# A change to a kernel

A Trainium2 kernel in Tile. Each change is traced through the code before it is run; then its result is given, and at the end why.

## The inputs

From the reference program:

~~~python
D_MODEL = 2048
BATCH = 1
SEQ = 256
DEPTH = 1
HEAD_DIM = 64
N_Q_HEADS = 16
N_KV_HEADS = 2
GQA_GROUP = N_Q_HEADS // N_KV_HEADS
ATTN_WIDTH = N_Q_HEADS * HEAD_DIM
KV_WIDTH = N_KV_HEADS * HEAD_DIM
WINDOW = 128
BLOCK = 128
MIX_WIDTH = D_MODEL
CONV_WIDTH = MIX_WIDTH - ATTN_WIDTH
CONV_GROUP_SIZE = 64
N_CONV_GROUPS = CONV_WIDTH // CONV_GROUP_SIZE
CONV_KERNEL = 31
IN_WIDTH = ATTN_WIDTH + 2 * KV_WIDTH + 2 * CONV_WIDTH
D_FF = 5632
LN_EPS = 1e-5
DEEPNORM_ALPHA = (2.0 * DEPTH) ** 0.25
DEEPNORM_BETA = (8.0 * DEPTH) ** -0.25
ATTN_SCALE = 1.0 / math.sqrt(HEAD_DIM)
kernel_name = "hymba_swa_sink_conformer_conv_macaron_deepnorm"
_drawn_inputs = setup_inputs
def setup_inputs(seed: int = 0) -> dict:
    key = jax.random.key(seed)
    ks = jax.random.split(key, 24)
    L = DEPTH
    nrm = lambda k, shape, s: jax.random.normal(k, shape, jnp.float32) * s
    gain = lambda k, n: 1.0 + nrm(k, (L, n), 0.02)
    return {
        "x": nrm(ks[0], (BATCH, SEQ, D_MODEL), 1.0),
        "ffn1_w_gate": nrm(ks[1], (L, D_MODEL, D_FF), D_MODEL ** -0.5),
        "ffn1_w_up": nrm(ks[2], (L, D_MODEL, D_FF), D_MODEL ** -0.5),
        "ffn1_w_down": nrm(ks[3], (L, D_FF, D_MODEL), D_FF ** -0.5 * DEEPNORM_BETA),
        "ln1_g": gain(ks[4], D_MODEL),
        "ln1_b": nrm(ks[5], (L, D_MODEL), 0.02),
        "w_in": nrm(ks[6], (L, D_MODEL, IN_WIDTH), D_MODEL ** -0.5),
        "b_in": nrm(ks[7], (L, IN_WIDTH), 0.02),
        "attn_sinks": nrm(ks[8], (L, N_Q_HEADS), 0.5),
        "conv_dw_w": nrm(ks[9], (L, CONV_KERNEL, CONV_WIDTH), CONV_KERNEL ** -0.5),
        "conv_dw_b": nrm(ks[10], (L, CONV_WIDTH), 0.02),
        "conv_ln_g": gain(ks[11], CONV_WIDTH),
        "conv_ln_b": nrm(ks[12], (L, CONV_WIDTH), 0.02),
        "w_out": nrm(ks[13], (L, MIX_WIDTH, D_MODEL), MIX_WIDTH ** -0.5 * DEEPNORM_BETA),
        "b_out": nrm(ks[14], (L, D_MODEL), 0.02),
        "ln2_g": gain(ks[15], D_MODEL),
        "ln2_b": nrm(ks[16], (L, D_MODEL), 0.02),
        "ffn2_w_gate": nrm(ks[17], (L, D_MODEL, D_FF), D_MODEL ** -0.5),
        "ffn2_w_up": nrm(ks[18], (L, D_MODEL, D_FF), D_MODEL ** -0.5),
        "ffn2_w_down": nrm(ks[19], (L, D_FF, D_MODEL), D_FF ** -0.5 * DEEPNORM_BETA),
        "ln3_g": gain(ks[20], D_MODEL),
        "ln3_b": nrm(ks[21], (L, D_MODEL), 0.02),
    }
def setup_inputs(seed=0):
    import zlib
    import numpy as np
    out = dict(_drawn_inputs(seed))
    spreads = {}
    factors = {'ln1_g': 2.81,
     'b_in': 6.866,
     'attn_sinks': 48.72,
     'conv_dw_b': 6.252,
     'conv_ln_g': 102.507,
     'conv_ln_b': 102.192,
     'b_out': 29.601,
     'ln2_g': 2.712,
     'ln2_b': 2.874,
     'ln3_g': 23.669,
     'ln3_b': 22.844,
     'ln1_b': 5.714}
    for name, (base, spread) in spreads.items():
        noise = np.random.default_rng([zlib.crc32(name.encode()), seed]).standard_normal(out[name].shape)
        drawn = base * np.exp(spread * noise) if base else spread * noise
        out[name] = __import__('jax').numpy.asarray(drawn.astype(out[name].dtype))
    for name, factor in factors.items():
        out[name] = (out[name] * factor).astype(out[name].dtype)
    return out
~~~

## The kernel

This version passes the check below.

~~~python
import math
from contextlib import ExitStack
import concourse.bass as bass
import concourse.tile as tile
from concourse import mybir
from concourse._compat import with_exitstack
from concourse.masks import make_identity
F32 = mybir.dt.float32
F32R = mybir.dt.float32r
BF16 = mybir.dt.bfloat16
I32 = mybir.dt.int32
AF = mybir.ActivationFunctionType
ALU = mybir.AluOpType
AX = mybir.AxisListType
PSUM = bass.MemoryType.PSUM
P = 128
D = 2048
S = 256
DFF = 5632
KT = D // P
JT = DFF // P
JA = 24
JG = 2
NC_ = D // 512
HD = 64
NT = 8
CK = 31
ALPHA = 2.0 ** 0.25
SCALE = 1.0 / math.sqrt(HD)
EPS = 1e-5
NEG = -1e30
RSQRT_SEED = float(0x5F3759DF)
RAW_BUFS = 4
RING = 8
LEAD = 7
SKEW = 6
BC = 6
ORDER = "ccqqccqqccqqcc"
CAP = 1.6
CONV_AT = (1, 3, 1)
HB = 5
FINE = 2
POOL_FIRST = (2, 3)
POOL_SPLITS = range(8, 76)
ZB = 5
LN_AT = (
    {0: "z0 z1 z2 z3", 5: "t0 t1 | s0 s1", 6: "l t2 t3 | s2", 7: "l | s3", 8: "l", 9: "l"},
    {0: "z0 z1", 1: "l", 2: "l z2 z3", 3: "w", 6: "t0 t1 | s0", 7: "l t2 t3 | s1", 8: "l | s2", 9: "l | s3", 10: "l"},
)
ATT = (1, 1, 2, 2, 4, 6, 7)
ENGINES = {getattr(mybir.EngineType, e) for e in ("PE", "DVE", "Activation", "Pool", "SP")}
class Steps:
    def __init__(self, nc, pool, sources, pooled, xT, x_raw, xcat):
        self.nc, self.pool, self.sources, self.pooled = nc, pool, sources, pooled
        self.xT, self.x_raw, self.xcat = xT, x_raw, xcat
        self.loaded = self.open = self.whole = self.done = self.used = self.now = 0
        self.jobs, self.ready = [], {}
        self.later, self.background, self.backlog = [], None, 0.0
        self.most = 2 * len(sources)
    def get_x(self, k0, nk):
        k = slice(k0, k0 + nk)
        self.nc.sync.dma_start(self.x_raw[:, k], self.xT[:, k, :])
        self.jobs.append((None, self.x_raw[:, k], self.xcat[:, k]))
    def get(self, raw, n, at, width):
        src = self.sources[n // 2][:, (n % 2) * 1024 + at : (n % 2) * 1024 + at + width]
        self.nc.sync.dma_start(raw[:, at : at + width], src)
        self.jobs.append((n, raw[:, at : at + width], at))
    def load(self):
        while self.open < RAW_BUFS and self.loaded < 2 * len(self.sources):
            n = self.loaded
            self.loaded += 1
            self.open += 1
            raw = self.pool.tile([P, 1024], F32, tag="raw", name=f"raw{n}", bufs=RAW_BUFS)
            pieces = 2 if n < FINE else 1
            for q in range(pieces):
                if n < KT // 2:
                    self.get_x(2 * n + q, 2 // pieces)
                self.get(raw, n, q * 512, 1024 // pieces)
            self.jobs.append(("free", None, None))
    def split(self):
        nc = self.nc
        n, raw, at = self.jobs.pop(0)
        if n is None:
            nc.scalar.copy(at[:, :, 0, :], raw)
            nc.vector.tensor_tensor(out=at[:, :, 1, :], in0=raw, in1=at[:, :, 0, :].bitcast(F32), op=ALU.subtract)
        else:
            if n not in self.ready:
                self.ready[n] = [
                    self.pool.tile([P, 1024], F32R, tag=t, name=f"{t}{n}", bufs=RING) for t in ("hi", "lo")
                ]
            cols = slice(at, at + raw.shape[1])
            hi, lo = (t[:, cols] for t in self.ready[n])
            nc.scalar.copy(hi, raw)
            eng = nc.gpsimd if n in self.pooled else nc.vector
            eng.tensor_tensor(out=lo, in0=raw, in1=hi.bitcast(F32), op=ALU.subtract)
            if eng is nc.vector:
                self.vector(1.16, 1.3)
            if cols.stop == 1024:
                self.whole = n + 1
        while self.jobs and self.jobs[0][0] == "free":
            self.jobs.pop(0)
            self.open -= 1
            self.load()
    def ahead(self, most):
        while most > 0 and self.jobs:
            n = self.jobs[0][0]
            if n is not None and n >= min(self.used + LEAD, self.done + RING, self.most):
                break
            self.split()
            most -= 1
    def take(self):
        n = self.used
        self.used += 1
        while n >= self.whole:
            self.split()
        return self.ready.pop(n)
    def release(self):
        self.done += 1
    def until(self, n=None):
        self.most = 2 * len(self.sources) if n is None else self.used + n
    def at(self, delay, work, after=False):
        self.later.append((self.now + delay, after, work))
    def vector(self, us, ready=0.0):
        self.backlog = max(self.backlog, ready) + us
    def tensor(self, us):
        self.backlog = max(0.0, self.backlog - us)
    def tick(self, us):
        self.tensor(us)
        if self.background is not None:
            self.background()
    def step(self, us=2.6):
        self.now += 1
        self.tensor(us)
        for after in (False, True):
            due = [x for x in self.later if x[0] <= self.now and x[1] == after]
            self.later = [x for x in self.later if not (x[0] <= self.now and x[1] == after)]
            for x in due:
                x[2]()
            if not after:
                self.ahead(2)
        if self.background is not None:
            self.background()
@with_exitstack
def hybrid_layer(
    ctx: ExitStack, tc: tile.TileContext, xT, x, wu1, wd1, win, wout, wu2, wd2,
    rows, ln_cols, b_in, b_tok, sinks, cw, cpar, out,
):
    nc = tc.nc
    const = ctx.enter_context(tc.tile_pool(name="const", bufs=1))
    small = ctx.enter_context(tc.tile_pool(name="small", bufs=4))
    wpool = ctx.enter_context(tc.tile_pool(name="wpool", bufs=1))
    act = ctx.enter_context(tc.tile_pool(name="act", bufs=1))
    psA = ctx.enter_context(tc.tile_pool(name="psA", bufs=2, space=PSUM))
    psB = ctx.enter_context(tc.tile_pool(name="psB", bufs=4, space=PSUM))
    xcat = act.tile([P, KT, 2, S], F32R, tag="xcat", name="xcat0")
    sources = []
    def add_ffn(wu, wd):
        for j0, j1 in ((0, JA), (JA, JT)):
            for g in range(j0 // JG, j1 // JG):
                sources.extend(wu[g, q] for q in range(4))
            for c in range(NC_):
                sources.extend(wd[c, g] for g in range(j0 // 4, j1 // 4))
    add_ffn(wu1, wd1)
    first = 2 * len(sources)
    sources.extend(win[i] for i in range(26))
    for half in (0, 1):
        for c in range(NC_):
            sources.extend(wout[c, 2 * half + g] for g in range(2))
    second = 2 * len(sources)
    add_ffn(wu2, wd2)
    pooled = {first + i for i in POOL_SPLITS}
    for n in (first, second):
        pooled |= {n + i for i in POOL_FIRST}
    xt = act.tile([P, 2, D], F32, tag="xt", name="xt")
    st = Steps(nc, wpool, sources, pooled, xT, xt.rearrange("p b (k n) -> p (b k) n", n=S), xcat)
    st.load()
    ident = const.tile([P, P], F32, name="ident")
    make_identity(nc, ident)
    ident_b = const.tile([P, P], BF16, name="ident_b")
    nc.gpsimd.tensor_copy(ident_b, ident)
    mask = const.tile([P, 3 * P], BF16, name="mask")
    nc.gpsimd.memset(mask, 0.0)
    for lo_, base, mult, step in ((0, 0, 1, -1), (P, -1, -1, 1), (2 * P, 0, 1, -1)):
        nc.gpsimd.affine_select(
            out=mask[:, lo_ : lo_ + P], in_=mask[:, lo_ : lo_ + P], compare_op=ALU.is_ge,
            fill=NEG, base=base, pattern=[[step, P]], channel_multiplier=mult,
        )
    bias = const.tile([P, 26], F32, name="bias")
    cw_sb = const.tile([P, NT, CK], F32, name="cw_sb")
    cp_sb = const.tile([P, 3, NT], F32, name="cp_sb")
    psink = const.tile([P, NT, 2, 2], F32, name="psink")
    nsink = const.tile([P, NT, 2, 2], F32, name="nsink")
    def load_constants():
        nc.sync.dma_start(bias, b_in)
        nc.sync.dma_start(cw_sb, cw)
        nc.sync.dma_start(cp_sb, cpar)
        nc.sync.dma_start(
            psink, sinks.rearrange("t b h -> (t b h)").partition_broadcast(P).rearrange("p (t b h) -> p t b h", t=NT, b=2)
        )
        nc.gpsimd.tensor_scalar(out=nsink, in0=psink, scalar1=-1.0, scalar2=None, op0=ALU.mult)
        nc.gpsimd.tensor_scalar(out=bias[:, 18:], in0=bias[:, 18:], scalar1=0.5, scalar2=None, op0=ALU.mult)
        nc.gpsimd.tensor_scalar(out=cw_sb, in0=cw_sb, scalar1=0.5, scalar2=None, op0=ALU.mult)
    def load_tokens(b):
        nc.sync.dma_start(xt[:, b], x[b * P : (b + 1) * P, :])
        st.at(4, lambda: nc.scalar.mul(xt[:, b], xt[:, b], ALPHA))
    def row_chunk(r, c, name):
        t = act.tile([P, 512], F32, tag="bc", name=name, bufs=BC)
        nc.sync.dma_start(t, rows[r, c * 512 : (c + 1) * 512].partition_broadcast(P))
        return t
    waiting = []
    def settle():
        if waiting:
            waiting.pop(0)()
    def evacuate(ps, b, c, factor, stats, stay=False):
        x_ = xt[:, b, c * 512 : (c + 1) * 512]
        y = ps if stay else x_
        nc.vector.scalar_tensor_tensor(out=y, in0=ps, scalar=factor, in1=x_, op0=ALU.mult, op1=ALU.add)
        st.vector(0.66, 0.3)
        if stats is not None:
            settle()
            nc.vector.bn_stats(out=stats[b][:, c, :], in_=y)
    def new_stats(name):
        return [small.tile([P, NC_, 6], F32, tag=f"st{b}", name=f"{name}{b}", bufs=1) for b in range(2)]
    def rsqrt(var, y, between=()):
        v = small.tile([P, 1], F32, tag="rs_v", name="rs_v")
        w = small.tile([P, 1], F32, tag="rs_w", name="rs_w")
        t = small.tile([P, 1], F32, tag="rs_t", name="rs_t")
        nc.vector.tensor_scalar(out=v, in0=var, scalar1=EPS, scalar2=None, op0=ALU.add)
        nc.vector.tensor_scalar(
            out=y.bitcast(I32), in0=v.bitcast(I32), scalar1=-0.5, scalar2=RSQRT_SEED,
            op0=ALU.mult, op1=ALU.add,
        )
        nc.vector.tensor_scalar(out=w, in0=v, scalar1=-0.5, scalar2=None, op0=ALU.mult)
        for _ in range(3):
            if between:
                between.pop(0)()
            nc.vector.tensor_scalar(out=t, in0=y, scalar1=y, scalar2=w, op0=ALU.mult, op1=ALU.mult)
            nc.vector.tensor_scalar(out=y, in0=t, scalar1=1.5, scalar2=y, op0=ALU.add, op1=ALU.mult)
    def norm_to_features(b, stats, par, gcol, xc):
        mv, r = par[:, b, 0:2], par[:, b, 2:3]
        zs, tps = {}, []
        def turn(c):
            if c % 2 == 0:
                tps.append(psA.tile([P, 2, 4, P], F32, tag="gu", name=f"tp{b}_{c}"))
            tp = tps[c // 2][:, c % 2]
            for k in range(4):
                nc.tensor.transpose(tp[:, k], zs[c][:, k * P : (k + 1) * P], ident)
        def scale(c):
            tp = tps[c // 2][:, c % 2]
            k4, cols = slice(4 * c, 4 * c + 4), slice(b * P, (b + 1) * P)
            full = zs[c].rearrange("p (k n) -> p k n", k=4)
            for k in range(4):
                g, be = (lnp[:, gcol + n, 4 * c + k : 4 * c + k + 1] for n in range(2))
                nc.scalar.activation(full[:, k], tp[:, k], AF.Identity, scale=g, bias=be)
            nc.scalar.copy(xc[:, k4, 0, cols], full)
            waiting.append(lambda: nc.vector.tensor_tensor(
                out=xc[:, k4, 1, cols], in0=full, in1=xc[:, k4, 0, cols].bitcast(F32), op=ALU.subtract
            ))
        def centre(c):
            zs[c] = act.tile([P, 512], F32, tag="z", name=f"z{b}_{c}", bufs=ZB)
            nc.vector.scalar_tensor_tensor(
                out=zs[c], in0=xt[:, b, c * 512 : (c + 1) * 512], scalar=mv[:, 0:1],
                in1=rp.to_broadcast([P, 512]), op0=ALU.subtract, op1=ALU.mult,
            )
        parts = {"z": centre, "t": turn, "s": scale, "l": lambda c: settle(), "w": lambda c: st.until()}
        if b == 0:
            st.until(SKEW)
        nc.vector.bn_aggr(out=mv, in_=stats[b].rearrange("p c s -> p (c s)"))
        rsqrt(mv[:, 1:2], r, waiting)
        rp = psB.tile([P, 512], F32, tag="acc", name=f"rp{b}")[:, 0:1]
        nc.vector.tensor_copy(rp, r)
        for at, plan in LN_AT[b].items():
            for late, names in enumerate(plan.split("|")):
                for name in names.split():
                    work = lambda part=parts[name[0]], c=int(name[1:] or 0): part(c)
                    work() if at == 0 else st.at(at, work, late == 1)
    def residuals(par, row, more, eng, start, every):
        def scale():
            for b in range(2):
                nc.vector.tensor_scalar(
                    out=par[:, b, 3:4], in0=par[:, b, 2:3], scalar1=ALPHA, scalar2=None, op0=ALU.mult
                )
        st.at(start, scale)
        for c in range(NC_):
            at = start + 1 + c * every
            def get(c=c, at=at):
                g, be = row_chunk(row, c, f"rg{row}_{c}"), row_chunk(row + 1, c, f"rb{row}_{c}")
                bo = row_chunk(more, c, f"ro{row}_{c}") if more is not None else None
                ys = [xt[:, b, c * 512 : (c + 1) * 512] for b in range(2)]
                work = [lambda: nc.scalar.mul(be, be, ALPHA)]
                if more is not None:
                    work.append(lambda: eng.tensor_tensor(out=be, in0=be, in1=bo, op=ALU.add))
                for b in range(2):
                    work.append(lambda b=b: nc.vector.tensor_scalar(
                        out=ys[b], in0=ys[b], scalar1=par[:, b, 0:1], scalar2=par[:, b, 3:4],
                        op0=ALU.subtract, op1=ALU.mult,
                    ))
                    work.append(lambda b=b: eng.tensor_tensor(out=ys[b], in0=ys[b], in1=g, op=ALU.mult))
                    work.append(lambda b=b: eng.tensor_tensor(out=ys[b], in0=ys[b], in1=be, op=ALU.add))
                for n, x_ in enumerate(work):
                    st.at(5 + n, x_, True)
            st.at(at, get, True)
    def norm_to_rows(b, stats, par, gb, store, kept):
        mv, r = par[:, b, 0:2], par[:, b, 2:3]
        ys = [xt[:, b, c * 512 : (c + 1) * 512] for c in range(NC_)]
        ins = [kept.get((b, c), ys[c]) for c in range(NC_)]
        nc.vector.bn_aggr(out=mv, in_=stats[b].rearrange("p c s -> p (c s)"))
        def scaled(c):
            nc.vector.scalar_tensor_tensor(
                out=ins[c], in0=ins[c], scalar=mv[:, 0:1], in1=gb[c][0], op0=ALU.subtract, op1=ALU.mult
            )
        if b == 0:
            scaled(0)
            rsqrt(mv[:, 1:2], r, [lambda c=c: scaled(c) for c in range(1, NC_)])
        else:
            nc.vector.tensor_scalar(out=par[:, b, 3:4], in0=mv[:, 0:1], scalar1=-1.0, scalar2=None, op0=ALU.mult)
            nc.scalar.activation(ys[0], ys[0], AF.Identity, bias=par[:, b, 3:4])
            nc.gpsimd.tensor_tensor(out=ys[0], in0=ys[0], in1=gb[0][0], op=ALU.mult)
            rsqrt(mv[:, 1:2], r, [lambda c=c: scaled(c) for c in (1, 2)])
            nc.scalar.mul(ys[0], ys[0], r)
            nc.gpsimd.tensor_tensor(out=ys[0], in0=ys[0], in1=gb[0][1], op=ALU.add)
        for c in range(NC_) if b == 0 else (1, 2, 0, 3):
            if b == 1 and c == 3:
                scaled(3)
            if b == 0 or c > 0:
                nc.vector.scalar_tensor_tensor(
                    out=ys[c], in0=ins[c], scalar=r, in1=gb[c][1], op0=ALU.mult, op1=ALU.add
                )
            store(b, c, ys[c])
    def mm3(ps, s_hi, s_lo, m_hi, m_lo, start, stop):
        nc.tensor.matmul(ps, s_hi, m_hi, start=start, stop=False)
        nc.tensor.matmul(ps, s_hi, m_lo, start=False, stop=False)
        nc.tensor.matmul(ps, s_lo, m_hi, start=False, stop=stop)
    def token_mm(ps, lhs, k0, t, nk, b, w):
        for q in range(2):
            k = 2 * t + q
            at = (slice(None), k0 + k, slice(b * P, (b + 1) * P))
            n = slice(q * 512, (q + 1) * 512)
            mm3(ps, lhs[0][at], lhs[1][at], w[0][:, n], w[1][:, n], k == 0, k == nk - 1)
    def token_mm_part(ps, lhs, t, nk, b, w, low):
        for q in range(2):
            k = 2 * t + q
            at = (slice(None), k, slice(b * P, (b + 1) * P))
            n = slice(q * 512, (q + 1) * 512)
            if low:
                nc.tensor.matmul(ps, lhs[1][at], w[0][:, n], start=False, stop=k == nk - 1)
            else:
                nc.tensor.matmul(ps, lhs[0][at], w[0][:, n], start=k == 0, stop=False)
                nc.tensor.matmul(ps, lhs[0][at], w[1][:, n], start=False, stop=False)
    def token_group(xc, skew):
        lhs = (xc[:, :, 0, :], xc[:, :, 1, :])
        ps = [psB.tile([P, 512], F32, tag="acc", name=f"grp{b}") for b in range(2)]
        held = []
        for b in range(2 if skew else 0):
            for t in range(skew):
                if b == 0:
                    held.append(st.take())
                token_mm_part(ps[b], lhs, t, KT, b, held[t], False)
                if t > 0:
                    token_mm_part(ps[b], lhs, t - 1, KT, b, held[t - 1], True)
                    if b == 1:
                        st.release()
                if t == skew - 1:
                    token_mm_part(ps[b], lhs, t, KT, b, held[t], True)
                    if b == 1:
                        st.release()
                st.step()
        for t in range(skew, KT // 2):
            w = st.take()
            for b in range(2):
                token_mm(ps[b], lhs, 0, t, KT, b, w)
            st.release()
            st.step()
        return ps
    def tokens_by_pairs(lhs, k0, nk, factor):
        half = nk // 2
        for c in range(NC_):
            sums = [psB.tile([P, 512], F32, tag="acc", name=f"acc{b}") for b in range(2)]
            for t in range(0, half, 2):
                pair = []
                for b in range(2):
                    for n in range(2):
                        if b == 0:
                            pair.append(st.take())
                        token_mm(sums[b], lhs, k0, t + n, nk, b, pair[n])
                        if b == 1:
                            st.release()
                        if n == 0:
                            st.tick(1.36)
                    if t == half - 2:
                        evacuate(sums[b], b, c, factor, None)
                    st.step(1.36)
    def tokens_by(lhs, k0, nk, factor, stats, finish, kept=None):
        half = nk // 2
        order = [(c, t) for c in range(NC_) for t in range(half)]
        skew = SKEW if finish is not None else 0
        held, sums = [], {}
        for n, (c, t) in enumerate(order):
            if t == 0:
                sums[c] = [psB.tile([P, 512], F32, tag="acc", name="acc0")]
                if kept is not None and c in (1, 2):
                    sums[c].append(psA.tile([P, 2, 512], F32, tag="gu", name="acc1")[:, 0])
                else:
                    sums[c].append(psB.tile([P, 512], F32, tag="acc", name="acc1"))
                if kept is not None and c > 0:
                    kept[1, c] = sums[c][1]
            w = st.take()
            token_mm(sums[c][0], lhs, k0, t, nk, 0, w)
            if t == half - 1:
                evacuate(sums[c][0], 0, c, factor, stats)
            if n >= len(order) - skew:
                held.append((c, t, w))
            else:
                token_mm(sums[c][1], lhs, k0, t, nk, 1, w)
                st.release()
            if t == half - 1 and not held:
                evacuate(sums[c][1], 1, c, factor, stats, kept is not None and c > 0)
            if n == len(order) - 1 and skew:
                finish(0)
            st.step()
        for n, (c, t, w) in enumerate(held):
            token_mm(sums[c][1], lhs, k0, t, nk, 1, w)
            st.release()
            if t == half - 1:
                evacuate(sums[c][1], 1, c, factor, stats, kept is not None and c > 0)
            if n == skew - 1:
                finish(1)
            st.step()
    def ffn(xc, tag, skew, begun, prepare, finish, kept=None):
        with tc.tile_pool(name=f"ffn{tag}", bufs=2) as pool:
            for part, (j0, j1) in enumerate(((0, JA), (JA, JT))):
                n = j1 - j0
                hh = pool.tile([P, JA, S], F32R, tag="hh", name=f"hh{part}", bufs=1)
                hl = pool.tile([P, JA, S], F32R, tag="hl", name=f"hl{part}", bufs=1)
                for j in range(0, n, JG):
                    first = part == 0 and j == 0
                    ps = token_group(xc, skew if first else 0)
                    ht = pool.tile([P, 2, JG * P], F32, tag="ht", name="ht")
                    hf = pool.tile([P, JG, S], F32, tag="hf", name="hf")
                    def swiglu(ps=ps, ht=ht):
                        for b in range(2):
                            sl = pool.tile([P, JG * P], F32, tag="sl", name="sl")
                            nc.scalar.activation(sl, ps[b][:, : JG * P], AF.Silu)
                            nc.vector.tensor_tensor(out=ht[:, b], in0=sl, in1=ps[b][:, JG * P :], op=ALU.mult)
                    def turn(f, ht=ht, hf=hf):
                        for t in range(4):
                            src = ht[32 * t : 32 * t + 32].rearrange("p b (j f n) -> p f b j n", j=JG, n=32)
                            dst = hf[32 * f : 32 * f + 32].rearrange("p j (b t n) -> p t b j n", b=2, n=32)
                            nc.vector.transpose(dst[:, t], src[:, f])
                    def split(j=j, hf=hf, hh=hh, hl=hl):
                        js = slice(j, j + JG)
                        nc.scalar.copy(hh[:, js], hf)
                        nc.vector.tensor_tensor(out=hl[:, js], in0=hf, in1=hh[:, js].bitcast(F32), op=ALU.subtract)
                    swiglu()
                    for f in range(4):
                        st.at(1 + f, lambda f=f, turn=turn: turn(f), True)
                    st.at(5, split, True)
                    if first:
                        begun()
                if part == 1:
                    prepare(pool)
                stats = new_stats(f"st{tag}") if part == 1 else None
                tokens_by((hh, hl), 0, n, 0.5, stats, (lambda b: finish(b, stats)) if part == 1 else None,
                          kept if part == 1 else None)
    def params(name):
        return small.tile([P, 2, 4], F32, tag=name, name=name, bufs=1)
    lnp = const.tile([P, 4, KT], F32, name="lnp")
    const.tile([P, 8], F32, name="fill")
    def begun1():
        load_constants()
        nc.sync.dma_start(lnp, ln_cols)
        for b in range(2):
            st.at(8 + 4 * b, lambda b=b: load_tokens(b))
    x1 = act.tile([P, KT, 2, S], F32R, tag="xcat", name="xcat1")
    par1, par2, par3 = params("par1"), params("par2"), params("par3")
    ffn(xcat, "1", 0, begun1, lambda pool: None, lambda b, s: norm_to_features(b, s, par1, 0, x1))
    x2 = mixer(tc, nc, locals())
    rows3, kept = [], {}
    def prepare3(pool):
        for c in range(NC_):
            g = pool.tile([P, 512], F32, tag="g3", name=f"g3{c}", bufs=NC_)
            nc.sync.dma_start(g, rows[5, c * 512 : (c + 1) * 512].partition_broadcast(P))
            rows3.append((g, row_chunk(6, c, f"b3{c}")))
    def store(b, c, y):
        nc.sync.dma_start(out[b * P : (b + 1) * P, c * 512 : (c + 1) * 512], y)
    ffn(
        x2, "2", SKEW, lambda: residuals(par2, 3, None, nc.vector, 4, 6), prepare3,
        lambda b, s: norm_to_rows(b, s, par3, rows3, store, kept), kept,
    )
def mixer(tc, nc, env):
    act, small, psA, psB, st = env["act"], env["small"], env["psA"], env["psB"], env["st"]
    xt, x1, mm3, tokens_by = env["xt"], env["x1"], env["mm3"], env["tokens_by"]
    bias, cw_sb, cp_sb, nsink, psink = (env[k] for k in ("bias", "cw_sb", "cp_sb", "nsink", "psink"))
    ident, ident_b, mask = env["ident"], env["ident_b"], env["mask"]
    blk = [slice(b * P, (b + 1) * P) for b in range(2)]
    with tc.tile_pool(name="mix", bufs=1) as pool:
        mh = pool.tile([P, 2 * NT, S], F32R, name="mh")
        ml = pool.tile([P, 2 * NT, S], F32R, name="ml")
        cv = pool.tile([P, NT, S], F32, name="cv")
        bk = act.tile([P, 512], F32, tag="bc", name="bk", bufs=BC)
        nc.sync.dma_start(bk, env["b_tok"].partition_broadcast(P))
        grp = env["token_group"](x1, SKEW)
        kvq = pool.tile([P, 2, 512], F32, name="kvq")
        kT = pool.tile([P, S], F32, name="kT")
        qTs = {t: pool.tile([P, S], F32, tag="qT", name="qT", bufs=3) for t in range(2)}
        v = [kvq[:, b, P : 2 * P] for b in range(2)]
        for b in range(2):
            nc.vector.tensor_tensor(out=kvq[:, b], in0=grp[b], in1=bk, op=ALU.add)
        def turn_first():
            tq = psA.tile([P, 2, 512], F32, tag="gu", name="tq")
            for b in range(2):
                for n, col in enumerate((0, 2, 3)):
                    nc.tensor.transpose(
                        tq[:, n // 2, (n % 2) * S + b * P : (n % 2) * S + (b + 1) * P],
                        kvq[:, b, col * P : (col + 1) * P], ident,
                    )
            nc.scalar.copy(kT, tq[:, 0, :S])
            nc.scalar.copy(qTs[0], tq[:, 0, S:])
            nc.scalar.copy(qTs[1], tq[:, 1, :S])
            st.at(1, lambda: attend(0))
            st.at(4, lambda: attend(1))
        st.at(1, turn_first)
        env["residuals"](env["par1"], 0, 2, nc.gpsimd, 3, 8)
        def features(ps):
            for half in range(2):
                w = st.take()
                for q in range(8):
                    k = 8 * half + q
                    n = slice(q * P, (q + 1) * P)
                    mm3(ps, w[0][:, n], w[1][:, n], x1[:, k, 0, :], x1[:, k, 1, :], k == 0, k == KT - 1)
                    if q == 3:
                        st.tick(1.44)
                st.release()
                if half == 0:
                    st.step(1.44)
        hcs = [pool.tile([P, CK - 1 + S], F32, name=f"hc{i}") for i in range(HB)]
        for hc in hcs:
            nc.gpsimd.memset(hc[:, : CK - 1], 0.0)
        lanes, todo = [[], []], []
        def start(lane):
            i, hc = todo.pop(0)
            acc = psB.tile([P, 512], F32, tag="acc", name="conv")[:, :S]
            lane.extend(lambda k=k: tap(k, i, hc, acc) for k in range(CK))
            lane.pop(0)()
        def taps():
            active = [lane for lane in lanes if lane]
            for lane in lanes:
                if todo and not lane:
                    start(lane)
            while active and st.backlog < CAP:
                for lane in active:
                    lane.pop(0)()
                st.vector((0.52, 0.82)[len(active) - 1])
                active = [lane for lane in active if lane]
        def tap(k, i, hc, acc):
            if k == 0:
                nc.scalar.activation(
                    acc, hc[:, :S], AF.Identity, scale=cw_sb[:, i, 0:1], bias=cp_sb[:, 0, i : i + 1]
                )
            else:
                nc.vector.scalar_tensor_tensor(
                    out=acc if k < CK - 1 else cv[:, i], in0=hc[:, k : k + S], scalar=cw_sb[:, i, k : k + 1],
                    in1=acc, op0=ALU.mult, op1=ALU.add,
                )
        def glu(i, ps):
            hc = hcs[i % HB]
            sg = pool.tile([P, S], F32, tag="sg", name="sg", bufs=2)
            nc.scalar.activation(sg, ps[:, S:], AF.Tanh, bias=bias[:, 18 + i : 19 + i], scale=0.5)
            nc.scalar.activation(sg, sg, AF.Identity, bias=1.0)
            nc.vector.scalar_tensor_tensor(
                out=hc[:, CK - 1 :], in0=ps[:, :S], scalar=bias[:, 10 + i : 11 + i], in1=sg,
                op0=ALU.add, op1=ALU.mult,
            )
            st.vector(0.4, 2.2)
            todo.append((i, hc))
        spans = [slice(0, P), slice(P, 3 * P)]
        def attend(i):
            qT = qTs.pop(i)
            sc = psA.tile([P, 2, 512], F32, tag="gu", name="sc")
            rows = [slice(h * HD, (h + 1) * HD) for h in range(2)]
            for h in range(2):
                nc.tensor.matmul(sc[:, h, : 3 * P], ident_b, mask, start=True, stop=False)
            for h, r in enumerate(rows):
                nc.tensor.matmul(sc[:, h, :P], qT[r, :P], kT[r, :P], start=False, stop=False)
            for h, r in enumerate(rows):
                nc.tensor.matmul(sc[:, h, P : 3 * P], qT[r, P:], kT[r, :], start=False, stop=True)
            mx, se = (sc[:, :, 3 * P + n : 3 * P + n + 2].rearrange("p h b -> p b h") for n in (0, 2))
            nm = small.tile([P, 2, 2], F32, tag="nm", name="nm")
            sk = small.tile([P, 2, 2], F32, tag="se", name="sk")
            sm = small.tile([P, 2, 2], F32, tag="sm", name="sm")
            pr = pool.tile([P, 2, 3 * P], F32, tag="pr", name="pr", bufs=2)
            pT = pool.tile([P, 2, 3 * P], F32, tag="pT", name="pT", bufs=2)
            tps = []
            st.tensor(1.6)
            def most():
                for b in range(2):
                    nc.vector.tensor_reduce(out=mx[:, b], in_=sc[:, :, spans[b]], axis=AX.X, op=ALU.max)
                nc.vector.scalar_tensor_tensor(
                    out=nm, in0=mx, scalar=-SCALE, in1=nsink[:, i], op0=ALU.mult, op1=ALU.min
                )
                nc.vector.scalar_tensor_tensor(
                    out=sk, in0=mx, scalar=-SCALE, in1=psink[:, i], op0=ALU.mult, op1=ALU.add
                )
                nc.vector.tensor_scalar(out=sk, in0=sk, scalar1=0.0, scalar2=None, op0=ALU.min)
                st.vector(1.6, 0.4)
            def exps():
                for h in range(2):
                    for b in range(2):
                        nc.scalar.activation(
                            pr[:, h, spans[b]], sc[:, h, spans[b]], AF.Exp, bias=nm[:, b, h : h + 1], scale=SCALE,
                            accum_out=sm[:, b, h : h + 1],
                        )
                nc.scalar.activation(se, sk, AF.Exp)
            def shares():
                nc.vector.tensor_tensor(out=sm, in0=se, in1=sm, op=ALU.add)
                nc.vector.reciprocal(sm, sm)
                st.vector(0.4, 0.5)
            def divide():
                for h in range(2):
                    for b in range(2):
                        nc.scalar.mul(pr[:, h, spans[b]], pr[:, h, spans[b]], sm[:, b, h : h + 1])
            def turn():
                tp = psA.tile([P, 2, 512], F32, tag="gu", name="tp")
                for h in range(2):
                    for n in range(3):
                        nc.tensor.transpose(
                            tp[:, h, n * P : (n + 1) * P], pr[:, h, n * P : (n + 1) * P], ident
                        )
                nc.scalar.copy(pT, tp[:, :, : 3 * P])
                st.tensor(0.7)
                tps.append(tp)
            def values():
                o = tps[0][:, :, 3 * P :]
                st.tensor(0.9)
                rows = [slice(h * HD, (h + 1) * HD) for h in range(2)]
                for n, (ob, vb, start, stop) in enumerate(((0, 0, True, True), (1, 0, True, False), (1, 1, False, True))):
                    for h, r in enumerate(rows):
                        nc.tensor.matmul(o[r, ob], v[vb][:, r], pT[:, h, n * P : (n + 1) * P], start=start, stop=stop)
            def keep():
                o = tps[0][:, :, 3 * P :]
                m = [x_[:, i].rearrange("p (b n) -> p b n", b=2) for x_ in (mh, ml)]
                nc.scalar.copy(m[0], o)
                nc.vector.tensor_tensor(out=m[1], in0=o, in1=m[0].bitcast(F32), op=ALU.subtract)
                st.vector(0.4, 1.0)
            for n, (work, after) in zip(
                ATT, ((most, False), (exps, True), (shares, False), (divide, True), (turn, False), (values, False), (keep, False))
            ):
                st.at(n, work, after)
        st.background = taps
        nconv, nq = 0, 2
        for kind in ORDER:
            ps = psB.tile([P, 512], F32, tag="acc", name=f"in_{kind}")
            features(ps[:, :S])
            if kind == "c":
                st.step(1.44)
                features(ps[:, S:])
                glu(nconv, ps)
                nconv += 1
                st.step(1.44)
            else:
                qTs[nq] = pool.tile([P, S], F32, tag="qT", name="qT", bufs=3)
                nc.scalar.activation(qTs[nq], ps[:, :S], AF.Identity, bias=bias[:, nq : nq + 1])
                st.at(2, lambda i=nq: attend(i))
                nq += 1
                st.step(1.44)
        while st.later and any(x_[0] - st.now < 12 for x_ in st.later):
            st.step(0)
        def channel_norm(b):
            tk = psA.tile([P, 2, 512], F32, tag="gu", name="tk")
            cst = small.tile([P, 2, 6], F32, tag="cst", name="cst")
            mv = small.tile([P, 2], F32, tag="mv", name=f"cmv{b}")
            r = small.tile([P, 1], F32, tag="cr", name=f"cr{b}")
            for i in range(NT):
                nc.tensor.transpose(
                    tk[:, i // 4, (i % 4) * P : (i % 4 + 1) * P], cv[:, i, blk[b]], ident
                )
            def normed():
                for c in range(2):
                    nc.vector.bn_stats(out=cst[:, c], in_=tk[:, c])
                nc.vector.bn_aggr(out=mv, in_=cst.rearrange("p c s -> p (c s)"))
                env["rsqrt"](mv[:, 1:2], r)
                for c in range(2):
                    nc.vector.tensor_scalar(
                        out=cv[:, 4 * c : 4 * c + 4, blk[b]], in0=tk[:, c].rearrange("p (i n) -> p i n", i=4),
                        scalar1=mv[:, 0:1], scalar2=r, op0=ALU.subtract, op1=ALU.mult,
                    )
            def swish():
                zt = psA.tile([P, 2, 512], F32, tag="gu", name="zt")
                for i in range(NT):
                    nc.tensor.transpose(zt[:, i // 4, (i % 4) * P : (i % 4 + 1) * P], cv[:, i, blk[b]], ident)
                for c in range(2):
                    sw = act.tile([P, 4, P], F32, tag="z", name="sw", bufs=ZB)
                    for n in range(4):
                        i = 4 * c + n
                        nc.scalar.activation(
                            sw[:, n], zt[:, c, n * P : (n + 1) * P], AF.Silu,
                            bias=cp_sb[:, 2, i : i + 1], scale=cp_sb[:, 1, i : i + 1],
                        )
                    m = [x_[:, NT + 4 * c : NT + 4 * c + 4, blk[b]] for x_ in (mh, ml)]
                    nc.scalar.copy(m[0], sw)
                    nc.vector.tensor_tensor(out=m[1], in0=sw, in1=m[0].bitcast(F32), op=ALU.subtract)
            st.at(CONV_AT[0], normed)
            st.at(CONV_AT[1] + b, swish)
        def conv_end():
            if any(lanes) or todo:
                return taps()
            st.background = None
            st.at(1, lambda: channel_norm(0))
            st.at(1 + CONV_AT[2], lambda: channel_norm(1))
        st.background = conv_end
        env["tokens_by_pairs"]((mh, ml), 0, NT, 1.0)
        while st.background is not None:
            st.step()
        while any(x_[0] - st.now < 8 for x_ in st.later):
            st.step()
        stats = env["new_stats"]("stm")
        x2 = act.tile([P, KT, 2, S], F32R, tag="xcat", name="xcat2")
        tokens_by(
            (mh, ml), NT, NT, 1.0, stats, lambda b: env["norm_to_features"](b, stats, env["par2"], 2, x2)
        )
    return x2
def _layout(inputs):
    import numpy as np
    f = {k: np.asarray(v) for k, v in inputs.items()}
    x = f["x"][0]
    def cols(w, n):
        return w.reshape(KT, P, n, P).transpose(2, 1, 0, 3).reshape(n, P, KT * P)
    def rows_of(w):
        n = w.shape[0] // (4 * P)
        m = w.shape[1] // 512
        return w.reshape(n, 4, P, m, 512).transpose(3, 0, 2, 1, 4).reshape(m, n, P, 2048)
    def up(g, u):
        both = [w.reshape(D, JT // JG, 1, JG * P) for w in (g, u)]
        return rows_of(np.concatenate(both, axis=2).reshape(D, 2 * DFF))
    heads = np.stack([np.arange(NT), np.arange(NT) + NT], axis=1)
    qcols = (heads.reshape(-1)[:, None] * HD + np.arange(HD)).reshape(-1)
    order = np.concatenate([qcols, np.arange(1024, 3328)])
    w_in, b_in = f["w_in"][0][:, order], f["b_in"][0][order]
    win = cols(w_in, 26)
    seq, nc_, nq = [], 0, 2
    for kind in ORDER:
        if kind == "c":
            seq += [10 + nc_, 18 + nc_]
            nc_ += 1
        else:
            seq.append(nq)
            nq += 1
    first = np.concatenate([np.arange(1024, 1280), np.arange(2 * P)])
    w_out = f["w_out"][0]
    w_out = np.concatenate([w_out[qcols], w_out[1024:]], axis=0)
    return {
        "xT": x.T.reshape(KT, P, S).transpose(1, 0, 2),
        "x": x,
        "wu1": up(f["ffn1_w_gate"][0], f["ffn1_w_up"][0]),
        "wd1": rows_of(f["ffn1_w_down"][0]),
        "win": np.concatenate([rows_of(w_in[:, first])[0], win[seq]]),
        "wout": rows_of(w_out),
        "wu2": up(f["ffn2_w_gate"][0], f["ffn2_w_up"][0]),
        "wd2": rows_of(f["ffn2_w_down"][0]),
        "rows": np.stack([f[k][0] for k in ("ln1_g", "ln1_b", "b_out", "ln2_g", "ln2_b", "ln3_g", "ln3_b")]),
        "ln_cols": np.stack(
            [f[k][0].reshape(KT, P).T for k in ("ln1_g", "ln1_b", "ln2_g", "ln2_b")], axis=1
        ),
        "b_in": b_in.reshape(26, P).T,
        "b_tok": b_in[first],
        "sinks": np.stack([f["attn_sinks"][0].reshape(2, NT).T] * 2, axis=1),
        "cw": f["conv_dw_w"][0].T.reshape(NT, P, CK).transpose(1, 0, 2),
        "cpar": np.stack([f[k][0].reshape(NT, P).T for k in ("conv_dw_b", "conv_ln_g", "conv_ln_b")], axis=1),
    }
def kernel(**inputs):
    import numpy as np
    import concourse.bacc as bacc
    from concourse.bass_utils import run_bass_kernel_spmd as run
    nc = bacc.Bacc("TRN2", target_bir_lowering=False, num_devices=1, dynamic_dma_scratch_size=1024)
    arrays, args = {}, []
    for name, a in _layout(inputs).items():
        a = np.ascontiguousarray(a)
        arrays[f"in_{name}"] = a
        args.append(nc.dram_tensor(f"in_{name}", a.shape, mybir.dt.from_np(a.dtype), kind="ExternalInput").ap())
    args.append(nc.dram_tensor("out_0", (S, D), F32, kind="ExternalOutput").ap())
    with tile.TileContext(nc) as tc:
        with tc.manual_schedule(engines=ENGINES):
            hybrid_layer(tc, *args)
    r = run(nc, [arrays], core_ids=[0])
    return r.results[0]["out_0"].reshape(1, S, D)
~~~

## The check

Each version is built for the chip and then run in the instruction-level simulator with its race detector on. The run must end, and the outputs must be finite and agree with the reference within bounds. A version can fail by a data race, a semaphore race, a deadlock, NaN or inf, wrong values, a read of memory that it has not written, or a refusal by the build. The simulator fills memory that was never written with NaN and refuses most reads of bytes that still belong to an earlier tile. Tile gives a tile its slot at its first write; tiles of one tag take their slots in the order in which the code first writes them, while other ready work may be reordered; a deadlock over slots is found when the kernel is built. The race detector takes semaphore waits and drains, with what follows from them, as order. Queue order serves between TensorE's matmuls and transposes, except in the row-tile case below; on another engine it does not order a compute instruction's write after an earlier compute instruction's read, whatever the distance. It also counts as data races, when nothing orders them, two engines on one PSUM bank and 32-partition quadrant, reads included; two matmuls from different row tiles of one tiling mode into one bank and quadrant; and two Pool instructions in which different Q7 cores both read or both write the same 16 partitions, the cores being counted from each operand's start partition. A wait on an engine's compute instruction covers its earlier compute instructions. Most reads of SBUF or PSUM bytes last written under another tensor's name are refused, padding included.

## Change 1, to the kernel above

~~~diff
--- before.py
+++ after.py
@@ -331,22 +331,27 @@
         nc.tensor.matmul(ps, s_hi, m_hi, start=start, stop=False)
         nc.tensor.matmul(ps, s_hi, m_lo, start=False, stop=False)
         nc.tensor.matmul(ps, s_lo, m_hi, start=False, stop=stop)
+    def pair(ps, lhs, w, start, stop):
+        for c in (slice(0, 64), slice(64, P)):
+            nc.tensor.matmul(ps, lhs[c], w[c], start=start and c.start == 0, stop=stop and c.start == 64)
     def token_mm(ps, lhs, k0, t, nk, b, w):
         for q in range(2):
             k = 2 * t + q
             at = (slice(None), k0 + k, slice(b * P, (b + 1) * P))
             n = slice(q * 512, (q + 1) * 512)
-            mm3(ps, lhs[0][at], lhs[1][at], w[0][:, n], w[1][:, n], k == 0, k == nk - 1)
+            pair(ps, lhs[0][at], w[0][:, n], k == 0, False)
+            pair(ps, lhs[0][at], w[1][:, n], False, False)
+            pair(ps, lhs[1][at], w[0][:, n], False, k == nk - 1)
     def token_mm_part(ps, lhs, t, nk, b, w, low):
         for q in range(2):
             k = 2 * t + q
             at = (slice(None), k, slice(b * P, (b + 1) * P))
             n = slice(q * 512, (q + 1) * 512)
             if low:
-                nc.tensor.matmul(ps, lhs[1][at], w[0][:, n], start=False, stop=k == nk - 1)
+                pair(ps, lhs[1][at], w[0][:, n], False, k == nk - 1)
             else:
-                nc.tensor.matmul(ps, lhs[0][at], w[0][:, n], start=k == 0, stop=False)
-                nc.tensor.matmul(ps, lhs[0][at], w[1][:, n], start=False, stop=False)
+                pair(ps, lhs[0][at], w[0][:, n], k == 0, False)
+                pair(ps, lhs[0][at], w[1][:, n], False, False)
     def token_group(xc, skew):
         lhs = (xc[:, :, 0, :], xc[:, :, 1, :])
         ps = [psB.tile([P, 512], F32, tag="acc", name=f"grp{b}") for b in range(2)]
~~~

### Trace

1. The diff, hunk by hunk.
 - `pair(ps, lhs, w, start, stop)` is new. For `c` in partitions 0–63 and 64–127 it issues one matmul on `lhs[c]` and `w[c]` into the whole of `ps`. `start` is passed only with the first half, `stop` only with the second.
 - `token_mm` replaces one `mm3` (three matmuls of K=128) by three `pair` calls (six matmuls of K=64).
 - `token_mm_part` replaces its one or two matmuls by one or two `pair` calls.
 - No tile, tag, DMA or pool changes. The PSUM touched is what was passed as `ps`: "acc" tiles `[P, 512]` F32 in `psB`, and in `tokens_by` also `psA` "gu" halves `[:, 0]`. Each is 512 × 4 = 2048 bytes, so one bank.

2. Name and scope. Could `pair` collide with the list `pair = []` in `tokens_by_pairs`? That assignment makes a local of `tokens_by_pairs` only. `token_mm` looks up `pair` in `hybrid_layer`, where the new function is defined before any call. `mixer` receives the helpers through `locals()` and they keep their closures. The name is sound.

3. Shapes. `lhs[0][at]` with `at = (slice(None), k0 + k, slice(b * P, (b + 1) * P))` is [128, 128]; `[c]` leaves [64, 128]. `w[0][:, n]` is [128, 512]; `[c]` leaves [64, 512]. The output is [128, 512]: M=128, N=512, K=64. Both operands start at the same partition, 0 or 64, and both are F32R as before. The start partitions are among the 0/32/64/96 that the Trainium skill's TensorE page names for tile positions. `attend` already issues K=64 matmuls with `qT[r, :P], kT[r, :P]`, although in F32; for F32R at K=64 the Trainium skill does not say there is any prohibition. No printed line makes the build refuse it.

4. Arithmetic and flags. Do the halves add up to the same sum? Take k=0, the first trip of `token_mm` in the first `token_group` (`begun1` path, skew 0, KT=16). The order is:
 - hi·hi rows 0–63 with start=True
 - hi·hi rows 64–127 with start=False
 - hi·lo, two halves
 - lo·hi, two halves, stop False
 For a middle trip, t=3, q=1, k=7: no start and no stop. Last, t=7, q=1, k=15: `k == nk - 1` gives stop=True on the lo·hi rows 64–127. Issued strictly in turn, the first matmul clears the bank's bits and writes 128 partitions × 512 columns, and the other 95 of the 96 matmuls add. The sum is the K=128 sum in another rounding order, so values would agree if each ran alone.

5. `token_mm_part`: for skew=6, t=0, low=False, k=0 starts on rows 0–63 of hi·hi. The low parts follow with start=False, and the last has stop at k=15 on rows 64–127. The remaining trips of the group go through `token_mm`. `start` is given once per bank, so the flags close here too.

6. Row tiles. Which array rows does each half use? Rows come from the operands' start partition: `slice(0, 64)` lies on rows 0–63, position (0, 0), and `slice(64, P)` on rows 64–127, position (64, 0). The two use the same 64-row tiling mode and all 128 columns. Both write `ps`, the same [P, 512], hence one bank and all four quadrants.

7. What orders the second half after the first? Both are on TensorE, back to back, with no line between them and no other engine's work whose wait could come between. Tile's dependency for two TensorE instructions in one bank is queue order only. The Trainium skill's PSUM page states that different row tiles cannot access one PSUM bank at the same time, that the ISA does not restrict it and software must synchronise, and that two such writes into one bank and quadrant were measured to raise the collision error. The TensorE page describes row tiles as running concurrently, with starts a few nanoseconds apart. In-order start and end do not keep the streams apart: a 512-column stream overlaps its neighbour's nearly wholly.

8. Could the accumulation itself count as a wait? Accumulation is a write into PSUM under `has_written`; it posts and waits on no semaphore. The check's wording likewise takes queue order between TensorE's matmuls and transposes "except in the row-tile case below". No drain appears either. So the suspicion stands: for k=0, b=0 the pair hi·hi (rows 0–63) and hi·hi (rows 64–127) is unordered on one bank.

9. Does the original kernel contain the same pattern, which would weaken the finding?
 - In `attend`, h=0 uses rows 0–63 into `sc[:, 0, ...]` and h=1 rows 64–127 into `sc[:, 1, ...]`. `sc` is `[P, 2, 512]` F32, so h picks a different bank. Two matmuls of one h share the same row tile. The mask matmul that precedes them has K=128, thus the full array and another mode.
 - `values` writes `o[r, ob]` with K=128; those are column tiles at partitions 0 and 64 in disjoint quadrants.
 The old code therefore kept each row tile in its own bank; the new `pair` does not.

10. Other call sites.
 - `features` still calls `mm3` with K=128 and is unaffected.
 - `tokens_by`, `tokens_by_pairs` and `token_group` all reach `pair`, so the conflict recurs on every sum, including the `psA` halves in the last FFN.
 - Readers (`evacuate`, `swiglu`) depend on the last writes to the tile; Tile still tracks them, and a wait on the last TensorE instruction covers its earlier ones.
 - `take`/`release` and `done`/`used` counts are unchanged, so slot order on "hi" and "lo" is unaffected and no new deadlock arises.
 - No new bytes are read: the partitions 0–63 and 64–127 of each operand were all written by `split` or the feature copies.

11. Weighing. Names, shapes, flags, slots and initialised reads hold. The one fault is certain on every schedule and comes with the first two matmuls of the first FFN: two row tiles of one 64-row mode into one bank and its quadrants with nothing but queue order between. A build refusal over F32R at K=64 is a small remaining risk. The forecast is a data race in PSUM.

Verdict before the run: it fails with a data race (chance of passing: 4 in 100).

### Result

The version failed with a data race.

~~~text
PsumBankConflict: PSUM bank conflict (core 0): PE WRITE(grp0_127) and the earlier PE WRITE(grp0_127) both use PSUM bank 4, partitions 0-31, and nothing orders them: the earlier instruction is PE instruction #1 and engine PE is only synchronized with PE instructions through #0. PSUM collision: two Tensor Engine matmuls from different row tiles (stationary operands at SBUF partitions 0 and 64, tiling mode 64x128) write the same PSUM bank quadrant (partitions 0-127 and 0-127) without ordering. The PE array runs different row tiles of one tiling mode concurrently; on trn2 this is NRT error 1004 (PSUM_COLLISION) at 4 or more fp32 columns per matmul and silently wrong sums at 1-2 columns.
Prior Instruction I-142 :  PE Matmult wait:S[Activation_49]>=2 out=[dt.float32@grp0_127_set:[[512, 128], [1, 512]]] in=[dt.float32r@hi0_131_set:[[1024, 64], [1, 512]], dt.float32r@xcat0_75_set:[[8192, 64], [1, 128]]] start_tensor_calc=True stop_tensor_calc=False tile_size=(64, 128) tile_position=(0, 0) 
Current Instruction I-143 :  PE Matmult out=[dt.float32@grp0_127_set:[[512, 128], [1, 512]]] in=[dt.float32r@hi0_131_set+65536:[[1024, 64], [1, 512]], dt.float32r@xcat0_75_set+524288:[[8192, 64], [1, 128]]] start_tensor_calc=False stop_tensor_calc=False tile_size=(64, 128) tile_position=(64, 0) 
Current Instruction Traceback:
  File 
~~~

## Trying a fix

Step 7 of the trace found this: `pair` issues PE instruction #1 (I-142, tile_position (0, 0)) and I-143 (tile_position (64, 0)) into grp0_127, bank 4, one 64x128 mode, while PE is synchronized only through #0. Each switch of row tile in one bank needs a wait or an explicit drain here, the way back included.

~~~diff
--- before.py
+++ after.py
@@ -332,16 +332,23 @@
         nc.tensor.matmul(ps, s_hi, m_lo, start=False, stop=False)
         nc.tensor.matmul(ps, s_lo, m_hi, start=False, stop=stop)
-    def pair(ps, lhs, w, start, stop):
+    def pair(ps, terms, start, stop):
+        last = len(terms) - 1
         for c in (slice(0, 64), slice(64, P)):
-            nc.tensor.matmul(ps, lhs[c], w[c], start=start and c.start == 0, stop=stop and c.start == 64)
+            for i, (lhs, w) in enumerate(terms):
+                nc.tensor.matmul(
+                    ps, lhs[c], w[c], start=start and c.start == 0 and i == 0,
+                    stop=stop and c.start == 64 and i == last,
+                )
+            nc.vector.tensor_copy(probe, ps[:, 0:1])
     def token_mm(ps, lhs, k0, t, nk, b, w):
+        terms = []
         for q in range(2):
             k = 2 * t + q
             at = (slice(None), k0 + k, slice(b * P, (b + 1) * P))
             n = slice(q * 512, (q + 1) * 512)
-            pair(ps, lhs[0][at], w[0][:, n], k == 0, False)
-            pair(ps, lhs[0][at], w[1][:, n], False, False)
-            pair(ps, lhs[1][at], w[0][:, n], False, k == nk - 1)
+            terms += [(lhs[0][at], w[0][:, n]), (lhs[0][at], w[1][:, n]), (lhs[1][at], w[0][:, n])]
+        pair(ps, terms, t == 0, 2 * t + 2 == nk)
     def token_mm_part(ps, lhs, t, nk, b, w, low):
+        terms = []
         for q in range(2):
             k = 2 * t + q
@@ -349,8 +356,8 @@
             n = slice(q * 512, (q + 1) * 512)
             if low:
-                pair(ps, lhs[1][at], w[0][:, n], False, k == nk - 1)
+                terms.append((lhs[1][at], w[0][:, n]))
             else:
-                pair(ps, lhs[0][at], w[0][:, n], k == 0, False)
-                pair(ps, lhs[0][at], w[1][:, n], False, False)
+                terms += [(lhs[0][at], w[0][:, n]), (lhs[0][at], w[1][:, n])]
+        pair(ps, terms, not low and t == 0, low and 2 * t + 2 == nk)
     def token_group(xc, skew):
         lhs = (xc[:, :, 0, :], xc[:, :, 1, :])
@@ -471,5 +478,5 @@
         return small.tile([P, 2, 4], F32, tag=name, name=name, bufs=1)
     lnp = const.tile([P, 4, KT], F32, name="lnp")
-    const.tile([P, 8], F32, name="fill")
+    probe = const.tile([P, 8], F32, name="fill")[:, 0:1]
     def begun1():
         load_constants()
~~~

`tensor_copy` reads `ps` after each half, so VectorE waits for TensorE, and the next write to `ps` waits for that read. This orders both switches of row tile. The first matmul still carries `start`, the last `stop`. `attend` already has columns read whose last matmul had stop=False. Risks are a slot cycle through the added waits, a refused read of an open sum, and space for the now written `fill`; all look modest. Chance of passing: 80 in 100.

The patched version stopped with an error in the simulator.

~~~text
RuntimeError: Attempt to read from psum tensor grp0_127 but that data is in the middle of an accumulation group. 
~~~

### A second try, on top of the first

The run leaves the first cause standing and shows that its patch fell short: the simulator refuses a read from grp0_127 in the middle of an accumulation group. `tensor_copy(probe, ps[:, 0:1])` follows the first half, when `start` has been given and `stop` is still to come, so the handshake must avoid PSUM. The operand `w` can carry it. An in-place VectorE copy of a column that the last matmul of one half read has to wait for that matmul, and a next matmul that reads the column has to wait for the copy. Walking the terms backwards in the second half makes its first matmul such a reader. Each bank's next call starts on the row tile where the last one ended, so only the switch inside a call needs the wait.

~~~diff
--- before.py
+++ after.py
@@ -332,13 +332,18 @@
         nc.tensor.matmul(ps, s_hi, m_lo, start=False, stop=False)
         nc.tensor.matmul(ps, s_lo, m_hi, start=False, stop=stop)
+    ended = {}
     def pair(ps, terms, start, stop):
+        halves = [slice(0, 64), slice(64, P)]
+        near = 0 if start else ended[id(ps)]
+        ended[id(ps)] = 1 - near
         last = len(terms) - 1
-        for c in (slice(0, 64), slice(64, P)):
-            for i, (lhs, w) in enumerate(terms):
-                nc.tensor.matmul(
-                    ps, lhs[c], w[c], start=start and c.start == 0 and i == 0,
-                    stop=stop and c.start == 64 and i == last,
-                )
-            nc.vector.tensor_copy(probe, ps[:, 0:1])
+        for i, (lhs, w) in enumerate(terms):
+            c = halves[near]
+            nc.tensor.matmul(ps, lhs[c], w[c], start=start and i == 0, stop=False)
+        col = terms[-1][1][:, 0:1]
+        nc.vector.tensor_copy(col, col.bitcast(F32))
+        for i, (lhs, w) in enumerate(reversed(terms)):
+            c = halves[1 - near]
+            nc.tensor.matmul(ps, lhs[c], w[c], start=False, stop=stop and i == last)
     def token_mm(ps, lhs, k0, t, nk, b, w):
         terms = []
@@ -478,5 +483,5 @@
         return small.tile([P, 2, 4], F32, tag=name, name=name, bufs=1)
     lnp = const.tile([P, 4, KT], F32, name="lnp")
-    probe = const.tile([P, 8], F32, name="fill")[:, 0:1]
+    const.tile([P, 8], F32, name="fill")
     def begun1():
         load_constants()
~~~

The column spans all 128 partitions, so it overlaps the reads of both halves: TensorE to VectorE to TensorE is ordered by waits, with no PSUM read before `stop`. Values stay, since the column already holds F32R data. `start` resets the row order of a bank, and its last matmul carries `stop`. `fill` is unwritten again, and space is as before. Left are a slot cycle from the added VectorE waits and a refusal of the in-place copy. Chance of passing: 80 in 100.

The patched version passed the check.

The pass bears out that a wait at each switch of row tile in one bank removes the conflict, and that K=64 F32R sums agree with the reference; the patched version was not run on a chip. It cures the fault and keeps both halves. It gives up the overlap of the halves inside a call and holds VectorE's queue at each copy. Every call of `pair` is covered. Dropping the reversed terms or the `ended` bookkeeping was not tested alone.

## Why change 1 failed

The deciding rule is that queue order does not serve across row tiles of one tiling mode that write one PSUM bank and quadrant. The check and the message state it, and the PSUM page cited in step 7 puts the synchronization on software. Before the change, each of these sums was built from K=128 matmuls, which use all the rows, so no row tile had a neighbour in its bank.

The first try met a second rule: the simulator refuses a read of a PSUM tensor inside an open accumulation group. The columns of `attend` that its forecast leaned on are not the same case: another matmul into the same bank carries stop=True before `most` reads them. That page says the hardware allows a synchronised read of a partial sum, so this refusal came from the simulator and says nothing against the order that the try supplied.

The bank conflict is real on a chip. The same page records error 1004 for two row tiles in one bank and quadrant at 4 or more fp32 columns, and here there are 512.

The trace in hindsight. Steps 6 to 8 decided it, and they hold. Step 5 is false in one detail: with skew 6, `token_mm_part` runs only t = 0 to 5, so k reaches 11 and its stop at `k == nk - 1` never fires; the stop at k=15 comes from `token_mm` at t=7. The flags still close, and the verdict did not rest on this. Recounted: 16 values of k times 6 matmuls is 96, one clearing and 95 adding.

The doubt in steps 3 and 11 about F32R at K=64 is settled as far as the build and simulator go. The values of step 4 could not be compared in the failing version, which stopped first; the patched version, with the same products in another order, agreed within bounds. The recurrence at other call sites was not run by itself.

To carry over. When a matmul's contraction is split by partition range into accumulating pieces, check whether the pieces become different row tiles of one tiling mode writing one PSUM bank and quadrant; neither accumulation flags nor TensorE queue order separates them.
